# A change to a kernel

A Trainium2 kernel in raw Bass. Each change is traced through the code before it is run; then its result is given, and at the end why.

## The inputs

From the reference program:

~~~python
D_MODEL = 1024
BATCH = 1
SEQ = 256
DEPTH = 2
GRID_W = 64
CTX_LEN = 256
HEAD_DIM = 64
A_HEADS = 8
A_KV_HEADS = 2
A_WINDOW = 128
A_BLOCK = 128
B_HEADS = 8
NA_ROWS = 8
NA_COLS = 16
QA_W = A_HEADS * HEAD_DIM
KVA_W = A_KV_HEADS * HEAD_DIM
QKVB_W = B_HEADS * HEAD_DIM
EVEN_SPLITS = (QA_W, QA_W + KVA_W, QA_W + 2 * KVA_W, QA_W + 2 * KVA_W + QKVB_W, QA_W + 2 * KVA_W + 2 * QKVB_W)
EVEN_IN = QA_W + 2 * KVA_W + 3 * QKVB_W
EVEN_OUT = (A_HEADS + B_HEADS) * HEAD_DIM
C_HEADS = 16
C_Q_RANK = 384
C_KV_RANK = 256
C_NOPE = 64
C_ROPE = 32
C_V = 64
C_IN = C_Q_RANK + C_KV_RANK + C_ROPE
C_OUT = C_HEADS * C_V
Q_BLOCK = 128
D_FF = 4 * D_MODEL
N_EVEN = (DEPTH + 1) // 2
N_ODD = DEPTH // 2
ROPE_THETA = 10000.0
NORM_EPS = 1e-6
NEG_INF = -1e30
DEPTH_2 = 1
EPS = 1e-6
DN_HEADS = 4
DN_DK = 128
DN_DV = 128
DN_KEY = DN_HEADS * DN_DK
DN_VAL = DN_HEADS * DN_DV
DN_CONV = 3
CHUNK = 64
SC_WIDTH = 512
SC_CONV = 3
FN_GROUPS = 4
FN_GROUP_DIM = 128
N_BRANCH = 3
def setup_inputs(seed=0):
    out = dict(first_inputs(seed))
    for name, value in second_inputs(seed + 1).items():
        if name != "x":
            out[name + "_2"] = value
    return out
def setup_inputs(seed=0):
    import zlib
    import numpy as np
    out = dict(_drawn_inputs(seed))
    spreads = {}
    factors = {'norm_mix': 6.616,
     'a_q_norm': 8.0,
     'a_k_norm': 8.0,
     'a_sink': 8.0,
     'b_q_norm': 8.0,
     'b_k_norm': 8.0,
     'b_rpb': 8.0,
     'o_qa_norm': 8.0,
     'o_kva_norm': 6.375,
     'o_qn_nope': 8.0,
     'o_qn_rope': 8.0,
     'o_kn_nope': 8.0,
     'o_kn_rope': 8.0,
     'ctx_2': 52.552,
     'c_ctx_2': 64.0,
     'b_mod_2': 4.518,
     'norm1_g_2': 8.0,
     'dn_a_log_2': 3.57,
     'dn_dt_bias_2': 2.796,
     'dn_onorm_g_2': 200.0,
     'b_gate_2': 22.071,
     'norm2_g_2': 64.0,
     'final_g_2': 28.005,
     'w_fn_out_2': 5.574}
    for name, (base, spread) in spreads.items():
        noise = np.random.default_rng([zlib.crc32(name.encode()), seed]).standard_normal(out[name].shape)
        drawn = base * np.exp(spread * noise) if base else spread * noise
        out[name] = jnp.asarray(drawn.astype(out[name].dtype))
    for name, factor in factors.items():
        out[name] = (out[name] * factor).astype(out[name].dtype)
    return out
~~~

## The kernel

This version passes the check below. Parts that the changes do not touch are left out, as marked.

~~~python
from contextlib import ExitStack
import numpy as np
import concourse.bass as bass
from concourse import mybir
F32 = mybir.dt.float32
F32R = mybir.dt.float32r
ALU = mybir.AluOpType
ACT = mybir.ActivationFunctionType
AX = mybir.AxisListType
P = 128
D = 1024
DC = D // P
# ... lines 13 to 18 left out
HD = 64
EVEN_HEADS = 16
MLA_HEADS = 16
MLA_QK = 96
# ... lines 23 to 25 left out
DN_HEADS = 4
# ... lines 27 to 34 left out
    at, out = 0, {}
# ... lines 36 to 46 left out
SHARED, N_SHARED = columns([("ident", P), ("ones", P), ("eps", 1), ("stack", 2)])
C0, N_C0 = columns([("pair", P), ("rot", P), ("cos", LAT), ("sin", LAT), ("window", 2 * LAT), ("near", 2 * LAT)])
# ... lines 49 to 52 left out
def rope_tables(dims):
# ... lines 54 to 57 left out
    cos, sin = np.zeros((dims, LAT)), np.zeros((dims, LAT))
    swap = np.zeros((dims, dims))
    for part, pos in enumerate((t // GRID, t % GRID)):
        ang = pos[None, :].astype(np.float32) * inv[:, None].astype(np.float32)
        for second in range(2):
            rows = part * half + second * quarter + np.arange(quarter)
            cos[rows], sin[rows] = np.cos(ang), np.sin(ang)
# ... lines 65 to 67 left out
    return cos, sin, swap
def const_arrays():
    i, j = np.arange(P)[:, None], np.arange(P)[None, :]
    shared = np.zeros((P, N_SHARED), np.float32)
    shared[:, SHARED["ident"]] = i == j
# ... lines 73 to 77 left out
    cos, sin, swap = rope_tables(HD)
    c0[:, C0["cos"]], c0[:, C0["sin"]] = np.tile(cos, (2, 1)), np.tile(sin, (2, 1))
    c0[:, C0["rot"]] = np.kron(np.eye(2), swap).T
# ... lines 81 to 92 left out
    cos, sin, swap = rope_tables(32)
    c1[:64, C1["cos96"]] = 1.0
    c1[64:96, C1["cos96"]], c1[64:96, C1["sin96"]] = cos, sin
    rot = np.zeros((P, MLA_QK))
    rot[64:96, 64:96] = swap.T
    c1[:, C1["rot96"]] = rot
# ... lines 99 to 102 left out
    same = [i // s == j // s for s in LEVELS]
# ... lines 104 to 108 left out
    tok = np.concatenate([np.cos(ang), np.sin(ang)], 1) / 16.0
    c2[:, C2["dft_tok"]] = tok.reshape(2, P, 2 * LAT).transpose(1, 0, 2).reshape(P, 4 * LAT)
    ang = 2 * np.pi * ((i * j) % P) / P
    c2[:, C2["dft_cos"]], c2[:, C2["dft_nsin"]] = np.cos(ang) / P ** 0.5, -np.sin(ang) / P ** 0.5
    return {"shared": shared, "c0": c0, "c1": c1, "c2": c2}
WEIGHTS = {
# ... lines 115 to 117 left out
    "odd_in": (D, 512, 1), "odd_in_b": (D, 160, 1), "uq": (Q_RANK, 768, 2), "ukv": (KV_RANK, 1024, 2),
# ... lines 119 to 124 left out
def build(nc, dram, out):
    with ExitStack() as ctx:
# ... lines 127 to 129 left out
        def sem(name):
            if name not in sems:
                sems[name] = ctx.enter_context(nc.semaphore(name))
            return sems[name]
# ... lines 134 to 153 left out
        ident = shared[:, SHARED["ident"]]
# ... lines 155 to 183 left out
        prob = [take(TOK) for _ in range(4)]
        probT = [take(TOK) for _ in range(3)]
# ... lines 186 to 193 left out
        prob1 = [take(TOK) for _ in range(4)]
        probT1 = [take(TOK) for _ in range(3)]
# ... lines 196 to 225 left out
        kT = take(DN_HEADS, TOK)
        qT = take(DN_HEADS, LAT)
        vT = take(DN_HEADS, TOK)
# ... lines 229 to 237 left out
        beta, gl, G, tG, eG, eGL, eKD, nG, nbeG = (take(4, 8) for _ in range(9))
# ... lines 239 to 244 left out
        diagG, zA, zB, zC = slots(0, 2), slots(2, 2), slots(4, 2), work[:, 6 * 512:7 * 512]
# ... lines 246 to 249 left out
        Xb, VN, KD, BV, S = ([work[:, (2 * n + d) * 512:(2 * n + d + 1) * 512] for d in range(2)] for n in range(5))
# ... lines 251 to 263 left out
        def filled(eng, tag):
            b, _, n = groups[tag]
            eng.wait_ge(psum_filled[b], n + 1)
        def drained(eng, tag):
            b, n, _ = groups[tag]
            eng.wait_ge(psum_drained[b], n + 1)
# ... lines 270 to 307 left out
        ATT = {
            "even": dict(units=even_units(), scale=HD ** -0.5, prob=prob, probT=probT, width=TOK, lag=3),
# ... lines 310 to 316 left out
        def even_items():
            return [dict(tag=("even", i), rows=slice(0, P), w=TOK, mat=k0("pair"), scale=1.0,
                         outs=[(slice(0, P), par("gain_even")[:, i:i + 1], qk[:, i, :])]) for i in range(13)]
        def q_items():
            return [dict(tag=("uq", i), rows=slice(0, MLA_QK), w=LAT, mat=k1("mean96")[0:MLA_QK, :], scale=1.0,
# ... lines 322 to 327 left out
        def kr_items():
            return [dict(tag=("kr", 0), rows=slice(64, 96), w=TOK, mat=k1("mean96")[64:96, 64:96], scale=1.0,
                         outs=[(slice(64, 96), par("gain_kr")[64:96, :], krope[64:96, :])])]
        ITEMS = {"even": even_items(), "uq": q_items(), "uk": k_items(), "kr": kr_items()}
        ROPE = {
            "even": ([qk[:, c, 0:LAT] for c in (0, 1, 2, 3, 12)], slice(0, P), k0("rot"), k0("cos"), k0("sin"), rtmp,
                     [("even", c) for c in (0, 1, 2, 3, 12)]),
            "uq": ([q1[0:MLA_QK, i, :] for i in range(MLA_HEADS)], slice(0, MLA_QK), k1("rot96")[0:MLA_QK, :],
                   k1("cos96"), k1("sin96"), rtmp1, [("uq", i) for i in range(MLA_HEADS)]),
            "kr": ([krope[64:96, 0:LAT]], slice(64, 96), k1("rot96")[64:96, 64:96],
                   k1("cos96"), k1("sin96"), rtmp1, [("kr", 0)]),
# ... lines 339 to 344 left out
        def _(pe):
# ... lines 346 to 364 left out
            def take_block(name, blk):
# ... lines 366 to 368 left out
                rows, cols, _ = WEIGHTS[name]
# ... lines 370 to 391 left out
            def split_linear(name, blocks, hi, lo, width, tag, before=None):
                rows, cols, _ = WEIGHTS[name]
# ... lines 394 to 423 left out
            def ada_turn():
# ... lines 425 to 429 left out
                for mi in range(4):
# ... lines 431 to 434 left out
                    ins = nc.tensor.transpose(b[:, 2 * mi:2 * mi + 2], ada_row[0:2, 0, mi * P:(mi + 1) * P],
                                              ident[0:2, 0:2])
# ... lines 437 to 495 left out
            def rope(name, i):
                acts, rows, swap, _, _, _, src = ROPE[name]
                pe.wait_ge(sem(f"{name}_scaled"), src[i][1] + 1)
                t = (name, "rot", i)
                b = open_group(t)
                close(mm(b[rows, 0:LAT], swap, acts[i], start=True, stop=True), t)
            def attention(name):
# ... lines 503 to 505 left out
                for i in range(n + lag + 1):
                    if i < n:
# ... lines 508 to 511 left out
                        if u["bias"] is not None:
                            ins = mm(b[:, 0:LAT], ident, u["bias"], start=False, stop=True)
                        close(ins, t)
                    if name == "even" and i in ada_steps:
                        ada_part()
                    if lag <= i < n + lag:
# ... lines 518 to 522 left out
                        for kt in range(u["n"] // P):
                            ins = nc.tensor.transpose(b[:, kt * P:(kt + 1) * P],
                                                      a["prob"][j % 4][:, kt * P:(kt + 1) * P], ident)
# ... lines 526 to 537 left out
                    if name == "even" and i in ada_steps:
# ... lines 539 to 561 left out
            items = ITEMS["even"]
            for blk in range(3):
                w = take_block("even_in", blk)
                for mi in range(4):
                    i = blk * 4 + mi
                    product(("even", i), DC, lambda k: w[:, k, mi * P:(mi + 1) * P], lambda k: h[:, k, :],
                            before=h_ready("mix0") if i == 0 else None)
                    if mi == 3:
                        release_block(("even", i))
                    if i:
                        mean_of("even", i - 1)
            w = take_block("even_in_a", 0)
            product(("even", 12), DC, lambda k: w[:, k, 0:P], lambda k: h[:, k, :])
            mean_of("even", 11)
            for t in range(4):
                product(("va", t), DC, lambda k: h[:, k, t * P:(t + 1) * P], lambda k: w[:, k, P:2 * P], width=P)
                if t == 1:
                    mean_of("even", 12)
            release_block(("va", 3))
            w = take_block("even_in", 3)
            for t in range(4):
                product(("vb", t), DC, lambda k: h[:, k, t * P:(t + 1) * P], lambda k: w[:, k, :])
                rope("even", t)
            release_block(("vb", 3))
            rope("even", 4)
# ... lines 587 to 591 left out
            attention("even")
            linear("even_out", lambda k: h[:, k, :], TOK,
                   lambda k: drained(pe, ("even", "o", k)))
# ... lines 595 to 617 left out
            product(("kr", 0), DC, lambda k: w[:, k, P:P + 32], lambda k: h[:, k, :], rows=slice(64, 96))
            release_block(("kr", 0))
            mean_of("kr", 0)
            pe.wait_ge(sem("cq_scaled"), 3)
            for blk in range(2):
                w = take_block("uq", blk)
                for hi in range(8):
                    i = blk * 8 + hi
                    product(("uq", i), 3, lambda k: w[:, k, hi * MLA_QK:(hi + 1) * MLA_QK], lambda k: cq[:, k, :],
                            rows=slice(0, MLA_QK), width=LAT)
                    if hi == 7:
                        release_block(("uq", i))
                    if i:
                        mean_of("uq", i - 1)
                    if i >= 3:
                        rope("uq", i - 3)
            mean_of("uq", 15)
            rope("kr", 0)
            w = take_block("ukv", 0)
            pe.wait_ge(sem("ckv_scaled"), 2)
            for i in range(8):
                product(("uk", i), 2, lambda k: w[:, k, i * P:(i + 1) * P], lambda k: ckv[:, k, :])
                if i < 3:
                    rope("uq", 13 + i)
# ... lines 642 to 651 left out
            pe.wait_ge(sem("uq_roped"), MLA_HEADS)
# ... lines 653 to 670 left out
            def tokens_first(name, src, ready):
                for t in range(4):
                    pe.wait_ge(sem(ready), 4)
                    b = open_group((name, t))
                    for hd in range(DN_HEADS):
                        ins = nc.tensor.transpose(b[:, hd * P:(hd + 1) * P], src[:, hd, t * P:(t + 1) * P], ident)
# ... lines 677 to 702 left out
            for t in range(4):
                b = open_group(("G", t))
                mm(b[:, 0:4], k2("until0"), gl[:, t, 0:4], start=True, stop=True)
                mm(b[:, 4:8], k2("until1"), gl[:, t, 4:8], start=True, stop=True)
                close(mm(b[:, 8:16], ones, gl[:, t, :], start=True, stop=True), ("G", t))
# ... lines 708 to 717 left out
            def heads(tag, lhsT, rhs, which=None):
                b = open_group(tag, which)
                for hd in range(DN_HEADS):
                    ins = mm(b[:, hd * P:(hd + 1) * P], lhsT(hd), rhs(hd), start=True, stop=True)
                close(ins, tag)
            def hs(hd):
                return slice(hd * P, (hd + 1) * P)
            def level_products(n):
                li, t = divmod(n, 4)
                pe.wait_ge(sem("XR_ready"), n + 1)
                drained(pe, ("u", li, t))
                heads(("tt", li, t), lambda hd: XR[:, t, hs(hd)], lambda hd: ubuf[:, n % 2, hs(hd)])
                if li < len(LEVELS) - 1:
                    heads(("ti", li, t), lambda hd: ubuf[:, n % 2, hs(hd)], lambda hd: XR[:, t, hs(hd)])
            for n in range(8):
                t, d = divmod(n, 2)
                pe.wait_ge(sem("diag"), n + 1)
                b = open_group(("Gb", d, t))
                close(mm(b[:, :], ones, diagG[:, d, :], start=True, stop=True), ("Gb", d, t))
# ... lines 737 to 744 left out
            for li in range(len(LEVELS)):
                for t in range(4):
# ... lines 747 to 749 left out
                    heads(("u", li, t), lambda hd: lev[:, n % 3, hs(hd)], lambda hd: YR[:, n % 3, hs(hd)])
# ... lines 751 to 753 left out
            for s in range(4):
                for d in range(2):
                    t = SCAN[d][s]
                    n = 2 * s + d
                    if s:
                        drained(pe, ("S", d, s - 1))
                        heads(("ks", d, s), lambda hd: kT[:, hd, t * P:(t + 1) * P], lambda hd: S[d][:, hs(hd)])
                    if t < 2:
                        heads(("o1", d, s), lambda hd: qT[:, hd, t * P:(t + 1) * P], lambda hd: S[d][:, hs(hd)])
                    if s == 0:
                        pe.wait_ge(sem("TT_ready"), 8)
                for d in range(2):
# ... lines 766 to 768 left out
                    heads(("vn", d, s), lambda hd: TT[d][:, t, hs(hd)], lambda hd: Xb[d][:, hs(hd)])
                for d in range(2):
# ... lines 771 to 773 left out
                    if s < 3:
                        pe.wait_ge(sem("KD_ready"), n + 1)
                        heads(("S", d, s), lambda hd: KD[d][:, hs(hd)], lambda hd: VN[d][:, hs(hd)])
                    if t < 2:
                        heads(("o2", d, s), lambda hd: attnT[:, 2 * d + t, hs(hd)], lambda hd: VN[d][:, hs(hd)])
                if s < 3:
                    ada_step()
            for t in range(2):
                pe.wait_ge(sem("o_ready"), t + 1)
                b = open_group(("oT", t))
                for hd in range(DN_HEADS):
                    ins = nc.tensor.transpose(b[:, hs(hd)], otok[:, t, hs(hd)], ident)
# ... lines 786 to 812 left out
        def raw_part(q):
            n, at, size, _ = parts[q]
# ... lines 815 to 833 left out
        def _(sp):
            def load(dst, src, s):
                sp.dma_start(dst, src).then_inc(sem(s), 16)
            load(params[:, :], dram["params"], "consts_in")
            for n, (name, blk, tag) in enumerate(stream):
# ... lines 839 to 844 left out
                rows, cols, _ = WEIGHTS[name]
# ... lines 846 to 848 left out
        def _(act):
            A = nc.scalar.activation
            def load(dst, src, s):
                act.dma_start(dst, src).then_inc(sem(s), 16)
# ... lines 853 to 926 left out
            def mlp(name, width, func, end):
                ups = 0
                keep = HIDDEN_CHUNKS[name]
                total = sum(1 for s, _ in mlp_groups(name) if s == "up")
# ... lines 931 to 952 left out
            def attention(name):
# ... lines 954 to 956 left out
                for i in range(n + lag + 1):
                    if name == "even":
# ... lines 959 to 972 left out
                    if name == "even":
# ... lines 974 to 988 left out
            for i in range(13):
                item_square("even", i)
                if i:
                    item_root("even", i - 1)
            for t in range(4):
                copy_out(("va", t), v0[:, t, 512:640], P)
                if t == 1:
                    item_root("even", 12)
            for t in range(4):
                copy_out(("vb", t), v0[:, t, 0:512])
            attention("even")
# ... lines 1000 to 1019 left out
            item_square("kr", 0)
            drained(act, ("cq", 2))
            item_root("kr", 0)
            filled(act, ("kr", "mean", 0))
            for i in range(16):
                item_square("uq", i)
                if i == 1:
                    drained(act, ("kr", 0))
                    drained(act, ("ckv", 1))
                if i:
                    item_root("uq", i - 1)
            item_root("uq", 15)
            for i in range(8):
                if i == 0:
                    filled(act, ("uq", "mean", 15))
                item_square("uk", i)
                if i == 1:
                    drained(act, ("uq", 15))
# ... lines 1038 to 1069 left out
            for i in range(9):
                if i < 8:
                    src = kT[:, i, :] if i < 4 else qT[:, i - 4, :]
# ... lines 1073 to 1076 left out
                    A(sq[:, i % 2, 0:width], src, ACT.Square).then_inc(sem("l2_sq"), 1)
# ... lines 1078 to 1089 left out
            act.wait_ge(sem("G_parts"), 1)
            A(eG, G, ACT.Exp).then_inc(sem("G_exp"), 1)
# ... lines 1092 to 1100 left out
            for t in range(4):
                for d in range(2):
                    n = 2 * t + d
                    act.wait_ge(sem("zA"), n + 1)
                    for hd in range(DN_HEADS):
                        ins = A(zA[:, d, hd * P:(hd + 1) * P], zA[:, d, hd * P:(hd + 1) * P], ACT.Exp,
                                bias=G[:, t, 4 * d + hd:4 * d + hd + 1], scale=-1.0)
                    ins.then_inc(sem("decayA"), 1)
                    if t < 2:
                        act.wait_ge(sem("zB"), n + 1)
                        for hd in range(DN_HEADS):
# ... lines 1112 to 1118 left out
            for n in range(4 * len(LEVELS)):
                li, t = divmod(n, 4)
                if n >= 2:
                    pl, pt = divmod(n - 2, 4)
# ... lines 1123 to 1162 left out
        def _(dve):
            V = nc.vector
            count = [0]
            def link(ins):
                count[0] += 1
                ins.then_inc(sem("vector_chain"), 1)
                dve.wait_ge(sem("vector_chain"), count[0])
            ada = [0]
            def ada_turn():
# ... lines 1172 to 1176 left out
                V.tensor_tensor(mod[n][:, cols, :], bank(t)[:, 0:8].rearrange("p (m s) -> p m s", s=SIDES),
                                par(f"ada_b{n}").rearrange("p (m s) -> p m s", s=SIDES)[:, cols, :], ALU.add)\
                    .then_inc(free(t), 1)
            def ada_gains(n, at):
                for blk in range(4 + 6 * at):
                    drained(dve, ("adaT", n, blk))
                g = par(f"norms{n}").rearrange("p (m s) -> p m s", s=SIDES)
                link(V.scalar_tensor_tensor(out=gains[n][:, 8 * at:8 * at + 8, :],
                                            in0=mod[n][:, 8 + 24 * at:16 + 24 * at, :], scalar=1.0,
                                            in1=g[:, 8 * at:8 * at + 8, :], op0=ALU.add, op1=ALU.mult))
            def norm(name, width, n, at):
                drained(dve, (name, "ss"))
                link(V.reciprocal(root[:, 0, 0:width], root[:, 0, 0:width]))
                for c in range(DC):
                    for s in range(width // LAT):
                        cols = slice(s * LAT, (s + 1) * LAT)
                        V.scalar_tensor_tensor(out=h[:, c, cols], in0=x[:, c, cols],
                                               scalar=gains[n][:, at + c, s:s + 1], in1=root[:, 0, cols],
                                               op0=ALU.mult, op1=ALU.mult).then_inc(sem(f"{name}_m"), 1)
            def residual(name, n, at, width):
                for c in range(DC):
                    t = (name, c)
                    filled(dve, t)
                    for s in range(width // LAT):
                        cols = slice(s * LAT, (s + 1) * LAT)
                        ins = V.scalar_tensor_tensor(out=x[:, c, cols], in0=bank(t)[:, cols],
                                                     scalar=mod[n][:, at + c, s:s + 1], in1=x[:, c, cols],
                                                     op0=ALU.mult, op1=ALU.add)
                    ins.then_inc(free(t), 1)
            def item_scale(name, i):
                it = ITEMS[name][i]
                drained(dve, (name, "mean", i))
                r = root[it["rows"], i % 2, 0:it["w"]]
                link(V.reciprocal(r, r))
                for n, (rows, gain, dst) in enumerate(it["outs"]):
                    ins = V.scalar_tensor_tensor(out=dst, in0=bank(it["tag"])[rows, 0:it["w"]], scalar=gain,
                                                 in1=root[rows, i % 2, 0:it["w"]], op0=ALU.mult, op1=ALU.mult)
                    ins.then_inc(sem(f"{name}_part"), 1)
                dve.wait_ge(sem(f"{name}_part"), (i + 1) * len(it["outs"]))
                V.engine_nop().then_inc(sem(f"{name}_scaled"), 1)
                V.engine_nop().then_inc(free(it["tag"]), 1)
            def rope(name, i):
# ... lines 1219 to 1231 stand in the diff
                sinks = [0]
                lag = a["lag"]
                for i in range(n + lag + 2):
                    if name == "even":
                        if i - 1 in ada_ends[1:]:
                            ada_turn()
                    if i < n:
                        u = units[i]
                        t = (name, "s", i)
                        filled(dve, t)
                        link(V.reduce_max(stat[:, 0, i:i + 1], bank(t)[:, 0:u["n"]], AX.X))
                        if u["sink"] is None:
                            ins = V.tensor_scalar(stat[:, 1, i:i + 1], stat[:, 0, i:i + 1], -a["scale"], None, ALU.mult)
                        else:
                            ins = V.tensor_scalar(stat[:, 1, i:i + 1], stat[:, 0, i:i + 1], -a["scale"],
                                                  nsink[:, u["sink"]:u["sink"] + 1], ALU.mult, ALU.min)
                        ins.then_inc(sem(f"{name}_nb"), 1)
                    if name == "even":
                        split_until(ada_parts_by(i, 1))
                    if 1 <= i < n + 1:
                        j = i - 1
                        u = units[j]
                        drained(dve, (name, "s", j))
                        if u["sink"] is not None:
                            sinks[0] += 1
                            dve.wait_ge(sem("sink_exp"), sinks[0])
                            link(V.tensor_tensor(stat[:, 2, j:j + 1], stat[:, 2, j:j + 1], stat[:, 3, j:j + 1], ALU.add))
                        link(V.reciprocal(stat[:, 2, j:j + 1], stat[:, 2, j:j + 1]))
                        pr = a["prob"][j % 4][:, 0:u["n"]]
                        V.tensor_scalar(pr, pr, stat[:, 2, j:j + 1], None, ALU.mult).then_inc(sem(f"{name}_p"), 1)
                    if name == "even":
                        split_until(ada_parts_by(i, 2))
                    if i >= lag + 2 and units[i - lag - 2]["last"]:
                        c = units[i - lag - 2]["c"]
                        dve.wait_ge(sem(f"{name}_pv"), i - lag - 1)
                        V.tensor_copy(h[:, c, 0:a["width"]], bank((name, "o", c))[:, 0:a["width"]])\
# ... lines 1268 to 1277 left out
            def split_norm(name, width, n, at):
# ... lines 1279 to 1281 left out
                for c in range(DC + 1):
# ... lines 1283 to 1290 left out
                    if c:
                        for s in range(sides):
                            cols = slice(s * LAT, (s + 1) * LAT)
                            dve.wait_ge(sem(f"{name}_hi"), (c - 1) * sides + s + 1)
                            ins = V.scalar_tensor_tensor(out=h_lo[:, c - 1, cols], in0=sq[:, (c - 1) % 2, cols],
                                                         scalar=mod[n][:, at + c - 1, s:s + 1],
                                                         in1=h_hi[:, c - 1, cols].bitcast(F32),
                                                         op0=ALU.add, op1=ALU.subtract)
# ... lines 1299 to 1301 left out
            def mlp(name, width, end, n):
                total = sum(1 for s, _ in mlp_groups(name) if s == "up")
# ... lines 1304 to 1309 left out
                for step, i in mlp_groups(name):
                    if step == "up":
# ... lines 1312 to 1321 left out
                        V.engine_nop().then_inc(sem(f"{name}_full"), 1)
# ... lines 1323 to 1326 left out
                    else:
# ... lines 1328 to 1330 left out
                        for s in range(width // LAT):
                            cols = slice(s * LAT, (s + 1) * LAT)
                            ins = V.scalar_tensor_tensor(out=x[:, i % 8, cols], in0=bank(t)[:, cols],
                                                         scalar=mod[n][:, 40 + i % 8, s:s + 1], in1=x[:, i % 8, cols],
                                                         op0=ALU.mult, op1=ALU.add)
# ... lines 1336 to 1343 left out
            for _ in range(ADA_START):
                ada_turn()
            ada_gains(0, 0)
            dve.wait_ge(sem("x_in"), 32)
            norm("mix0", TOK, 0, 0)
            dve.wait_ge(sem("near_in"), 16)
            link(V.tensor_scalar(nsink, par("sink"), -1.0, None, ALU.mult))
            for hd in range(8):
                ins = V.scalar_tensor_tensor(out=near[:, hd, :], in0=near[:, hd, :], scalar=HD ** 0.5,
                                             in1=k0("near"), op0=ALU.mult, op1=ALU.add)
            link(ins)
            V.engine_nop().then_inc(sem("near_ready"), 1)
            for i in range(13):
                item_scale("even", i)
            for i in range(5):
                rope("even", i)
            attention("even")
            residual("even_out", 0, 16, TOK)
            ada_turn()
            ada_gains(0, 1)
            split_until(split[0] + PARTS - 1)
            split_norm("mlp0", TOK, 0, 24)
            mlp("mlp0", TOK, parts_before("mlp_down0"), 0)
            ada_turn()
            ada_gains(1, 0)
            dve.wait_ge(sem("c1_in"), 16)
            norm("mix1", TOK, 1, 0)
            for at, (name, n, width, dst) in enumerate((("cq", 3, LAT, cq), ("ckv", 2, TOK, ckv))):
                drained(dve, (name, "ss"))
                link(V.reciprocal(root[:, at, 0:width], root[:, at, 0:width]))
                for i in range(n):
                    t = (name, i)
                    link(V.scalar_tensor_tensor(out=dst[:, i, :], in0=bank(t)[:, 0:width],
                                                scalar=par(f"gain_{name}")[:, i:i + 1], in1=root[:, at, 0:width],
                                                op0=ALU.mult, op1=ALU.mult))
                    V.engine_nop().then_inc(free(t), 1)
                    V.engine_nop().then_inc(sem(f"{name}_scaled"), 1)
            item_scale("kr", 0)
            for i in range(16):
# ... lines 1383 to 1390 stand in the diff
            c1_done = None
            attention("odd")
            residual("odd_out", 1, 16, LAT)
            ada_turn()
            ada_gains(1, 1)
            split_until(split[0] + PARTS - 1)
            split_norm("mlp1", LAT, 1, 24)
            mlp("mlp1", LAT, parts_before("mlp_down1"), 1)
            ada_turn()
            ada_gains(2, 0)
            dve.wait_ge(sem("c2_in"), 16)
            dve.wait_ge(sem("ctx2_in"), 16)
            norm("mix2", TOK, 2, 0)
            for t in range(4):
                filled(dve, ("ba", t))
                V.tensor_copy(gsum[:, t, :], bank(("ba", t))[:, 0:16]).then_inc(free(("ba", t)), 1)
                drained(dve, ("ba", t))
                link(V.tensor_tensor(dtmp[:, 0, t, :], gsum[:, t, 8:16], par("dt_bias"), ALU.add))
            link(V.tensor_scalar(dtmp[:, 2], dtmp[:, 0], -1.0, None, ALU.mult))
            link(V.tensor_tensor(dtmp[:, 1], dtmp[:, 0], dtmp[:, 2], ALU.max))
            V.tensor_scalar(dtmp[:, 0], dtmp[:, 0], 0.0, None, ALU.max).then_inc(sem("ba_dt"), 1)
            dve.wait_ge(sem("ba_dt"), 1)
            dve.wait_ge(sem("gate_parts"), 3)
            link(V.tensor_tensor(dtmp[:, 0], dtmp[:, 0], dtmp[:, 2], ALU.add))
            for t in range(4):
                link(V.scalar_tensor_tensor(out=gl[:, t, :], in0=dtmp[:, 0, t, :], scalar=-1.0,
                                            in1=decay[:, 0:8], op0=ALU.mult, op1=ALU.mult))
            V.engine_nop().then_inc(sem("g_ready"), 1)
            def conv3(dst, src, taps, width, first):
                link(first(dst[:, 0:width], src[:, 0:width], taps[:, 1:2]))
                for tap, d0, s0 in ((0, 1, 0), (2, 0, 1)):
                    o = dst[:, 0:LAT].rearrange("p (r c) -> p r c", c=GRID)[:, :, d0:d0 + GRID - 1]
                    i = src[:, 0:LAT].rearrange("p (r c) -> p r c", c=GRID)[:, :, s0:s0 + GRID - 1]
                    ins = V.scalar_tensor_tensor(out=o, in0=i, scalar=taps[:, tap:tap + 1], in1=o,
                                                 op0=ALU.mult, op1=ALU.add)
                    if width == TOK:
                        o = dst[:, LAT + d0:TOK - 1 + d0]
                        i = src[:, LAT + s0:TOK - 1 + s0]
                        link(ins)
                        ins = V.scalar_tensor_tensor(out=o, in0=i, scalar=taps[:, tap:tap + 1], in1=o,
                                                     op0=ALU.mult, op1=ALU.add)
# ... lines 1432 to 1435 left out
            for i in range(12):
# ... lines 1437 to 1443 left out
                V.engine_nop().then_inc(sem("conv"), 1)
                V.engine_nop().then_inc(free(t), 1)
            sc_taps = par("conv_sc").rearrange("p (c t) -> p c t", t=3)
            def short_conv(i):
                filled(dve, ("sx", i))
                drained(dve, ("scc", i))
                V.tensor_tensor(sc_tmp[:, 0, :], bank(("sx", i))[:, 0:LAT], scx[:, i, :], ALU.mult)\
                    .then_inc(free(("sx", i)), 1)
                drained(dve, ("sx", i))
                conv3(sc_tmp[:, 1, :], sc_tmp[:, 0, :], sc_taps[:, i, :], LAT, scaled)
                link(V.tensor_copy(scx[:, i, :], sc_tmp[:, 1, :]))
            def short_gate(i):
                drained(dve, ("sb", i))
                link(V.tensor_tensor(scx[:, i, :], scx[:, i, :], scb[:, i, :], ALU.mult))
                V.engine_nop().then_inc(sem("sc_ready"), 1)
            for i in range(8):
                name = "k" if i < 4 else "q"
                width = TOK if i < 4 else LAT
                drained(dve, ("l2", i))
                link(V.reciprocal(root[:, i % 2, 0:width], root[:, i % 2, 0:width]))
                a = kT[:, i, :] if i < 4 else qT[:, i - 4, :]
                V.scalar_tensor_tensor(out=a, in0=a, scalar=1.0 if i < 4 else P ** -0.5, in1=root[:, i % 2, 0:width],
                                       op0=ALU.mult, op1=ALU.mult).then_inc(sem(f"{name}_unit"), 1)
            for t in range(4):
                filled(dve, ("G", t))
                V.tensor_copy(gsum[:, t, :], bank(("G", t))[:, 0:16]).then_inc(free(("G", t)), 1)
                drained(dve, ("G", t))
            V.tensor_copy(G, gsum[:, :, 0:8])
            link(V.tensor_copy(tG, gsum[:, :, 8:16]))
            link(V.tensor_scalar(nG, G, -1.0, None, ALU.mult))
            link(V.tensor_tensor(dtmp[:, 0], tG, G, ALU.subtract))
            V.engine_nop().then_inc(sem("G_parts"), 1)
            dve.wait_ge(sem("G_exp"), 3)
            dve.wait_ge(sem("gate_parts"), 3)
            link(V.tensor_tensor(nbeG, beta, eG, ALU.mult))
            link(V.tensor_scalar(nbeG, nbeG, -1.0, None, ALU.mult))
            def hs(hd):
                return slice(hd * P, (hd + 1) * P)
            def by_head(a):
# ... lines 1483 to 1496 stand in the diff
                filled(dve, tg)
                link(V.tensor_tensor(by_head(zA[:, d, :]), by_head(bank(tg)[:, :]), spread(k2(f"off{d}")), ALU.add))
                V.engine_nop().then_inc(sem("zA"), 1)
                if t < 2:
                    link(V.tensor_tensor(by_head(zB[:, d, :]), by_head(bank(tg)[:, :]), spread(k2(f"offT{d}")),
                                         ALU.subtract))
                    V.engine_nop().then_inc(sem("zB"), 1)
                V.engine_nop().then_inc(free(tg), 1)
            def decayed(n):
                t, d = divmod(n, 2)
                tk, tq = ("kk", t), ("qk", t)
                filled(dve, tk)
                dve.wait_ge(sem("decayA"), n + 1)
                dst = Amat[:, t, :] if d == 0 else zC
                for hd in range(DN_HEADS):
                    ins = V.scalar_tensor_tensor(out=dst[:, hs(hd)], in0=bank(tk)[:, hs(hd)],
                                                 scalar=beta[:, t, 4 * d + hd:4 * d + hd + 1], in1=zA[:, d, hs(hd)],
                                                 op0=ALU.mult, op1=ALU.mult)
                link(ins)
                if d:
                    V.engine_nop().then_inc(free(tk), 1)
                    V.tensor_tensor(Amat[:, t, :], Amat[:, t, :], zC, ALU.add).then_inc(sem("A_ready"), 1)
                    dve.wait_ge(sem("A_ready"), t + 1)
                if t < 2:
                    filled(dve, tq)
                    dve.wait_ge(sem("decayB"), n + 1)
# ... lines 1523 to 1538 stand in the diff
                filled(dve, ("tt", li, t))
                V.tensor_tensor(Y[:, t, :], Y[:, t, :], bank(("tt", li, t))[:, :], ALU.subtract)\
                    .then_inc(free(("tt", li, t)), 1)
                if li < len(LEVELS) - 1:
                    filled(dve, ("ti", li, t))
                    dve.wait_ge(sem("XR_ready"), n + 1)
                    V.tensor_tensor(X[:, t, :], X[:, t, :], bank(("ti", li, t))[:, :], ALU.subtract)\
                        .then_inc(free(("ti", li, t)), 1)
            dve.wait_ge(sem("inv_start"), 4)
            for n in range(4 * len(LEVELS)):
                li, t = divmod(n, 4)
                if n >= 3:
                    filled(dve, ("u", *divmod(n - 3, 4)))
                if li:
                    drained(dve, ("tt", li - 1, t))
                V.tensor_tensor(by_head(YR[:, n % 3, :]), by_head(Y[:, t, :]),
                                spread(k2("within")[:, li * P:(li + 1) * P]), ALU.mult).then_inc(sem("YR_ready"), 1)
                if n >= 3:
                    take_off(n - 3)
            for n in range(4 * len(LEVELS) - 3, 4 * len(LEVELS)):
                take_off(n)
            dve.wait_ge(sem("lev_ready"), 4 * len(LEVELS))
            dve.wait_ge(sem("XR_ready"), 4 * len(LEVELS))
            for t in range(4):
                drained(dve, ("tt", len(LEVELS) - 1, t))
                for d in range(2):
                    V.tensor_tensor(by_head(TT[d][:, t, :]), by_head(Y[:, t, :]), spread(k2(f"until{d}")), ALU.mult)\
                        .then_inc(sem("TT_ready"), 1)
            for s in range(4):
                for d in range(2):
                    t = SCAN[d][s]
                    def col(a, hd):
                        return a[:, t, 4 * d + hd:4 * d + hd + 1]
                    if s:
                        filled(dve, ("vn", d, s - 1))
                        filled(dve, ("S", d, s - 1))
# ... lines 1575 to 1577 left out
                    for hd in range(DN_HEADS):
                        ins = V.tensor_scalar(dst[:, hs(hd)], vtok[t][:, hd // 2, (hd % 2) * P:(hd % 2 + 1) * P],
                                              col(beta, hd), None, ALU.mult)
                    link(ins)
                    if s == 0:
                        V.engine_nop().then_inc(sem("X_ready"), 1)
                    if s < 3:
                        for hd in range(DN_HEADS):
                            ins = V.tensor_scalar(KD[d][:, hs(hd)], ktok[:, t, hs(hd)], col(eKD, hd), None, ALU.mult)
                        link(ins)
                        V.engine_nop().then_inc(sem("KD_ready"), 1)
                if s:
                    for d in range(2):
                        t = SCAN[d][s]
                        filled(dve, ("ks", d, s))
                        for hd in range(DN_HEADS):
                            ins = V.scalar_tensor_tensor(out=Xb[d][:, hs(hd)], in0=bank(("ks", d, s))[:, hs(hd)],
                                                         scalar=col(nbeG, hd), in1=BV[d][:, hs(hd)],
                                                         op0=ALU.mult, op1=ALU.add)
                        link(ins)
                        V.engine_nop().then_inc(free(("ks", d, s)), 1)
                        V.engine_nop().then_inc(sem("X_ready"), 1)
                for d in range(2):
                    t = SCAN[d][s]
                    if t < 2:
                        filled(dve, ("o1", d, s))
                        for hd in range(DN_HEADS):
                            ins = V.scalar_tensor_tensor(out=otok[:, t, hs(hd)], in0=bank(("o1", d, s))[:, hs(hd)],
                                                         scalar=col(eG, hd), in1=otok[:, t, hs(hd)],
                                                         op0=ALU.mult, op1=ALU.add)
                        link(ins)
                        V.engine_nop().then_inc(free(("o1", d, s)), 1)
                for d in range(2):
                    t = SCAN[d][s]
                    if s < 3:
                        filled(dve, ("S", d, s))
                        for hd in range(DN_HEADS):
                            if s == 0:
                                ins = V.tensor_copy(S[d][:, hs(hd)], bank(("S", d, s))[:, hs(hd)])
                            else:
                                ins = V.scalar_tensor_tensor(out=S[d][:, hs(hd)], in0=S[d][:, hs(hd)],
                                                             scalar=col(eGL, hd), in1=bank(("S", d, s))[:, hs(hd)],
                                                             op0=ALU.mult, op1=ALU.add)
                        link(ins)
                        V.engine_nop().then_inc(free(("S", d, s)), 1)
                    if t < 2:
                        filled(dve, ("o2", d, s))
                        link(V.tensor_tensor(otok[:, t, :], otok[:, t, :], bank(("o2", d, s))[:, :], ALU.add))
                        V.engine_nop().then_inc(free(("o2", d, s)), 1)
                if s < 3:
                    ada_turn()
            V.engine_nop().then_inc(sem("o_ready"), 1)
            V.engine_nop().then_inc(sem("o_ready"), 1)
            for t in range(2):
                filled(dve, ("oT", t))
                V.tensor_copy(onT[:, :, t * P:(t + 1) * P], by_head(bank(("oT", t))[:, :])).then_inc(free(("oT", t)), 1)
            for i in range(4):
                drained(dve, ("on", i))
                r = root[:, i % 2, 0:LAT]
                link(V.reciprocal(r, r))
                link(V.tensor_tensor(r, r, zs[:, i, :], ALU.mult))
                V.scalar_tensor_tensor(out=onT[:, i, :], in0=onT[:, i, :], scalar=par("onorm"), in1=r,
                                       op0=ALU.mult, op1=ALU.mult).then_inc(sem("on_ready"), 1)
            for at, name in ((8, "sc_out"), (16, "fn_out"), (0, "dn_out")):
                for c in range(DC):
                    t = (name, c)
                    filled(dve, t)
                    drained(dve, ("gate", at + c))
                    V.tensor_tensor(gates[:, at + c, :], gates[:, at + c, :], bank(t)[:, 0:LAT], ALU.mult)\
                        .then_inc(free(t), 1)
                    if name == "dn_out":
                        drained(dve, t)
                        drained(dve, ("fn_out", c))
                        drained(dve, ("sc_out", c))
                        link(V.tensor_tensor(merged[:, c, :], gates[:, c, :], gates[:, 8 + c, :], ALU.add))
                        V.tensor_tensor(merged[:, c, :], merged[:, c, :], gates[:, 16 + c, :], ALU.add)\
                            .then_inc(sem("merged_ready"), 1)
            residual("o2", 2, 16, LAT)
            ada_gains(2, 1)
            split_until(split[0] + PARTS - 1)
            split_norm("ffn", LAT, 2, 24)
            ada_turn()
            mlp("ffn", LAT, parts_before("ffn_out"), 2)
            drained(dve, ("final", "ss"))
            link(V.reciprocal(root[:, 0, 0:LAT], root[:, 0, 0:LAT]))
            for c in range(DC):
                V.scalar_tensor_tensor(out=h[:, c, 0:LAT], in0=x[:, c, 0:LAT], scalar=par("final_g")[:, c:c + 1],
# ... lines 1665 to 1670 stand in the diff
            drained(pool, ("vt", 3))
            for t in range(4):
                for hd in range(DN_HEADS):
                    nc.gpsimd.tensor_copy(X[:, t, hd * P:(hd + 1) * P], ident)
                    ins = nc.gpsimd.tensor_copy(Y[:, t, hd * P:(hd + 1) * P], ident)
                ins.then_inc(sem("inv_start"), 1)
            pool.wait_ge(sem("inv_start"), 4)
            def by_head(a):
# ... lines 1679 to 1684 stand in the diff
                if n >= 3:
                    filled(pool, ("u", *divmod(n - 3, 4)))
                nc.gpsimd.tensor_tensor(by_head(lev[:, n % 3, :]), by_head(Amat[:, t, :]), spread("between", li), ALU.mult)\
                    .then_inc(sem("lev_ready"), 1)
            drained(pool, ("f2", 3))
            pool.wait_ge(sem("sc_ready"), 1)
            level_part(0)
            for n in range(4 * len(LEVELS)):
                li, t = divmod(n, 4)
                if n < 4 * len(LEVELS) - 1:
                    level_part(n + 1)
                if li == 0:
                    pool.wait_ge(sem("A_ready"), 4)
                else:
                    drained(pool, ("ti", li - 1, t))
                nc.gpsimd.tensor_tensor(by_head(XR[:, t, :]), by_head(X[:, t, :]), spread("within", li), ALU.mult)\
                    .then_inc(sem("XR_ready"), 1)
def kernel(**inputs):
    import concourse.bacc as bacc
    from concourse.bass_utils import run_bass_kernel_spmd
    a = {k: np.ascontiguousarray(np.asarray(v)) for k, v in inputs.items()}
    def feature_major(t):
        return t.T.reshape(-1, P, t.shape[0]).transpose(1, 0, 2)
    def column(v):
        return v.reshape(-1, P).T
    def rows(v):
        return np.broadcast_to(v.reshape(1, -1), (P, v.size))
    def twice(v):
        return np.repeat(column(v), 2, axis=1)
    def pack(w, cols):
        k, n = w.shape
        return w.reshape(k // P, P, n // cols, cols).transpose(2, 1, 0, 3).reshape(n // cols, P, -1)
    def pack_split(w, cols):
        k, n = w.shape
        return w.reshape(k // P, P, n // cols, cols // P, P).transpose(2, 1, 3, 0, 4).reshape(n // cols, P, -1)
    def sides(u, v):
# ... lines 1721 to 1724 left out
    w = {
# ... lines 1726 to 1731 left out
        "uq": pack(a["o_w_uq"][0], 768),
# ... lines 1733 to 1782 left out
~~~

## The check

Each version is built for the chip and then run in the instruction-level simulator with its race detector on. The run must end, and the outputs must be finite and agree with the reference within bounds. A version can fail by a data race, a semaphore race, a deadlock, NaN or inf, wrong values, a read of memory that it has not written, or a refusal by the build. The simulator fills memory that was never written with NaN and refuses most reads of bytes that still belong to an earlier tile.

## Change 1, to the kernel above

~~~diff
--- before.py
+++ after.py
@@ -1219,13 +1219,10 @@
                 acts, rows, _, cos, sin, tmp, src = ROPE[name]
                 t = (name, "rot", i)
                 filled(dve, t)
+                if i >= 2:
+                    dve.wait_ge(sem(f"{name}_roped"), i - 1)
                 V.tensor_tensor(tmp[rows, i % 2, :], bank(t)[rows, 0:LAT], sin[rows, :], ALU.mult)\
                     .then_inc(free(t), 1)
-                dve.wait_ge(sem(f"{name}_scaled"), src[i][1] + 1)
-                link(V.tensor_tensor(acts[i], acts[i], cos[rows, :], ALU.mult))
-                drained(dve, t)
-                V.tensor_tensor(acts[i], acts[i], tmp[rows, i % 2, :], ALU.add).then_inc(sem(f"{name}_roped"), 1)
-                dve.wait_ge(sem(f"{name}_roped"), i + 1)
             def attention(name):
                 a = ATT[name]
                 units, n = a["units"], len(a["units"])
@@ -1383,8 +1380,11 @@
                 item_scale("uq", i)
                 if i >= 3:
                     rope("uq", i - 3)
+            dve.wait_ge(sem("uq_roped"), 13)
             rope("kr", 0)
             for i in range(8):
+                if i == 1:
+                    dve.wait_ge(sem("kr_roped"), 1)
                 if i < 3:
                     rope("uq", 13 + i)
                 item_scale("uk", i)
@@ -1483,14 +1483,6 @@
                 return a.rearrange("p (h c) -> p h c", c=P)
             def spread(m):
                 return m.unsqueeze(1).to_broadcast([P, DN_HEADS, P])
-            def diagonal(n):
-                t, d = divmod(n, 2)
-                if t:
-                    filled(dve, ("Gb", d, t - 1))
-                for hd in range(DN_HEADS):
-                    ins = V.tensor_scalar(diagG[:, d, hs(hd)], ident, G[:, t, 4 * d + hd:4 * d + hd + 1], None, ALU.mult)
-                link(ins)
-                V.engine_nop().then_inc(sem("diag"), 1)
             def masked_sums(n):
                 t, d = divmod(n, 2)
                 tg = ("Gb", d, t)
@@ -1523,16 +1515,12 @@
                     link(V.tensor_tensor(attnT[:, 2 * d + t, :], bank(tq)[:, :], zB[:, d, :], ALU.mult))
                     if d:
                         V.engine_nop().then_inc(free(tq), 1)
-            diagonal(0)
             for n in range(9):
-                if n < 7:
-                    diagonal(n + 1)
                 if n < 8:
                     masked_sums(n)
                 if n:
                     decayed(n - 1)
-                if n < 8:
-                    (short_conv if n < 4 else short_gate)(n % 4)
+                    (short_conv if n < 5 else short_gate)((n - 1) % 4)
             link(V.memset(otok[:, :, :], 0.0))
             def take_off(n):
                 li, t = divmod(n, 4)
@@ -1665,6 +1653,23 @@
                                        in1=root[:, 0, 0:LAT], op0=ALU.mult, op1=ALU.mult).then_inc(sem("result"), 1)
         @block.gpsimd
         def _(pool):
+            def rope(name, i):
+                acts, rows, _, cos, _, tmp, src = ROPE[name]
+                t = (name, "rot", i)
+                filled(pool, t)
+                pool.wait_ge(sem(f"{name}_scaled"), src[i][1] + 1)
+                nc.gpsimd.tensor_tensor(acts[i], acts[i], cos[rows, :], ALU.mult).then_inc(sem(f"{name}_cos"), 1)
+                pool.wait_ge(sem(f"{name}_cos"), i + 1)
+                drained(pool, t)
+                nc.gpsimd.tensor_tensor(acts[i], acts[i], tmp[rows, i % 2, :], ALU.add)\
+                    .then_inc(sem(f"{name}_roped"), 1)
+            for i in range(5):
+                rope("even", i)
+            for i in range(13):
+                rope("uq", i)
+            rope("kr", 0)
+            for i in range(13, 16):
+                rope("uq", i)
             pool.wait_ge(sem("kr_roped"), 1)
             for hd in range(MLA_HEADS):
                 nc.gpsimd.tensor_copy(k1h[64:96, hd, :], krope[64:96, :]).then_inc(sem("kr_copied"), 1)
@@ -1679,6 +1684,14 @@
                 return a.rearrange("p (h c) -> p h c", c=P)
             def spread(name, li):
                 return k2(name)[:, li * P:(li + 1) * P].unsqueeze(1).to_broadcast([P, DN_HEADS, P])
+            pool.wait_ge(sem("G_parts"), 1)
+            for n in range(8):
+                t, d = divmod(n, 2)
+                if t:
+                    filled(pool, ("Gb", d, t - 1))
+                nc.gpsimd.tensor_tensor(by_head(diagG[:, d, :]), ident.unsqueeze(1).to_broadcast([P, DN_HEADS, P]),
+                                        G[:, t, 4 * d:4 * d + 4].unsqueeze(2).to_broadcast([P, DN_HEADS, P]),
+                                        ALU.mult).then_inc(sem("diag"), 1)
             def level_part(n):
                 li, t = divmod(n, 4)
                 pool.wait_ge(sem("A_ready"), t + 1)
~~~

### Trace

1. The diff, hunk by hunk.
- Hunk 1, vector `rope`: gains `wait_ge({name}_roped, i - 1)` for i >= 2 and keeps the sin product from bank `(name, "rot", i)` into `tmp[rows, i % 2]`. It loses the `_scaled` wait, the cos product, `drained`, the add and the `_roped` wait.
- Hunk 2, vector stream: adds `uq_roped >= 13` before `rope("kr", 0)`, and `kr_roped >= 1` at i == 1. Both concern `rtmp1`.
- Hunk 3: `diagonal` is removed from vector (`diagG`, `diag`).
- Hunk 4: `diagonal` calls go; `short_conv` and `short_gate` move to one trip later (`scx`, `sc_tmp`, `sc_ready`).
- Hunk 5: gpsimd gets `rope`, with new semaphores `{name}_cos`, and now increments `{name}_roped`.
- Hunk 6: gpsimd writes `diagG[:, d, :]` and increments `diag`, after `G_parts >= 1`.

2. Operand legality. The gpsimd instructions name `acts[i]`, `cos`, `tmp`, `diagG`, `ident` and `G`; none is `bank(t)`, and `filled(pool, t)` is only a semaphore wait. The Trainium skill (PSUM — Partial Sum Buffer) bars GpSimd from PSUM, and the bank read stays on vector. All three operands of each rope instruction use the same `rows`. In hunk 6 both inputs broadcast to [128, 4, 128], the shape of `by_head(diagG[:, d, :])`, with dim 0 as the partition dim. Element (p, h, c) is `ident[p, c] * G[p, t, 4d + h]`, as in the removed `diagonal`.

3. One gpsimd rope trip. Is the in-place cos product ordered after the matmul that reads `acts[i]`? `filled(pool, t)` waits for the close of `mm(b[rows, 0:LAT], swap, acts[i])`, so yes. The `_scaled` wait orders it after `item_scale`. The add waits on `_cos >= i + 1` and on `drained(pool, t)`, whose increment rides on the vector instruction that writes `tmp`. The names count separately: `uq_cos` runs 1 to 13, `kr_cos` reaches 1, and `uq_cos` continues at 14 for i = 13. Each threshold is met only by trip i.

4. `tmp` slot reuse within one name. Trip i writes slot i % 2, last read by gpsimd add i - 2, which raises `_roped` to i - 1. At i = 2 vector waits for 1 (add 0, slot 0). At i = 4 of even it waits for 3 (add 2), and at i = 12 of uq for 11 (add 10). These match.

5. `rtmp1` shared by kr and uq. Vector order after the 16-trip loop: `uq_roped >= 13`, `rope("kr", 0)` (slot 0, rows 64:96), `rope("uq", 13)` (slot 1), `kr_roped >= 1`, `rope("uq", 14)` (slot 0), `rope("uq", 15)` (slot 1).
- The kr write follows add 12, the last reader of slot 0, through the wait for 13.
- Trip 13 waits for 12, which is add 11, the last reader of slot 1.
- Trip 14 overwrites rows 64:96 of slot 0, which the kr add reads; `kr_roped >= 1` closes that.
- Trip 15 waits for 14, which is add 13.

6. Is there a cycle among the rope waits? Gpsimd trip 12 needs the PE `rope("uq", 12)`, issued at i = 15 before `rope("kr", 0)`, and the vector sin product 12, issued before the wait for 13. The kr trip needs nothing on vector after `rope("kr", 0)`, which precedes `kr_roped >= 1`. PE, vector and gpsimd all run 0 to 12, kr, 13 to 15, so no wait points forward.

7. Waits that leave the vector queue. Before the change vector finished each add before going on, so every later vector increment implied roped data. Now `attention("even")` and `attention("odd")` start on vector while gpsimd may still write `qk` or `q1`. The PE holds `pe.wait_ge(sem("uq_roped"), MLA_HEADS)`, which 16 gpsimd adds meet, and gpsimd holds `kr_roped >= 1` before copying `krope`. The PE lines 587 to 591, between `rope("even", 4)` and `attention("even")`, are left out, so the matching even wait is not confirmed. Whether `rtmp` shares bytes with `prob` or `stat` is also left out. The first vector write in `attention` follows `filled(dve, (name, "s", 0))`, which lies behind those PE waits.

8. First write of `diagG`. `diagG` is `slots(0, 2)`, and the `take` lists show memory handed out phase by phase. The removed `diagonal(0)` ran on vector after `G_exp >= 3`, `gate_parts >= 3` and the two `nbeG` links. The gpsimd write runs after `G_parts >= 1`, `drained(pool, ("vt", 3))` and `inv_start >= 4`. `G_parts` is raised on vector after the `kT`/`qT` scaling loop and the `G` copies, so all earlier vector work is behind it. On vector only waits for scalar work and the `nbeG` products are skipped, and they name `eG`, `beta` and `nbeG`, which come from `take(4, 8)`. `G` is written by an unlinked `tensor_copy`, but later links precede `G_parts`. The definition of `slots` is left out.

9. `diagG` reuse. Trip n writes slot d = n % 2. At n = 2 (t = 1, d = 0) `filled(pool, ("Gb", 0, 0))` waits for the matmul that read slot 0. At n = 7 it waits for `("Gb", 1, 2)`. The PE waits `diag >= n + 1`, raised by the writing instruction itself, with gpsimd as sole incrementer; eight increments meet eight waits. Trips 0 and 1 write disjoint slots. The loop needs only PE groups `Gb`, whose banks vector frees in `masked_sums` without waiting on later gpsimd work; `sc_ready` and `A_ready` are waited on after the loop.

10. Shifted short convolution. `decayed(n - 1)` is indented under `if n:`, and the new line shares that indentation. n = 1 to 4 give `short_conv(0..3)`; n = 5 to 8 give `short_gate(0..3)` through (n - 1) % 4 = 0 to 3. All eight calls remain, in order. Is `free(("sx", i))` now too late? It comes after `masked_sums(i + 1)` and `decayed(i)`, which need PE groups `Gb` n = i + 1, `kk` and `qk`. The old order issued `short_conv(i)` after `masked_sums(i)`. A cycle would need one of those groups to open on the bank of `("sx", i)`. The bank assignment and the PE position of `sx` are left out. The first `sc_ready` moves from trip 4 to trip 5; its printed waiter is gpsimd before `level_part(0)`, and no vector instruction in trips 0 to 5 waits on `lev_ready`.

11. Weighing. No printed line shows a fault. The riskiest new access is the vector write of `rtmp1` slot 0 in `rope("uq", 14)` against the gpsimd kr add, closed by `dve.wait_ge(sem("kr_roped"), 1)`. The open places are the first `diagG` write against earlier users of `slots(0, 2)`, the bank of `("sx", i)` and the even-layer PE wait, all resting on lines left out. The forecast is a pass, with a data race as the likeliest alternative and a deadlock after it.

Verdict before the run: it passes the check (chance of passing: 64 in 100).

### Result

The version failed with a data race.

~~~text
RaceCondition: Serialization hazard (Pool instruction with Q7 core 4 reading SBUF partitions 64-79 then Pool instruction with Q7 core 0 reading SBUF partitions 64-79): the earlier instruction is Pool instruction #41 and engine Pool is only synchronized with Pool instructions through #40 when the current instruction issues; two Q7 cores both reading, or both writing, the same 16 SBUF partitions at the same time can corrupt data and hang the Pool engine (seen on trn2 hardware). Make the Pool engine wait for the earlier instruction's completion before it issues the current one.
Earlier instruction:
I-18234 :  PL TensorTensor wait:S[psum_drained1]>=60 out=[dt.float32@slab_set+7168:[[28396, 96], [1, 256]]] in=[dt.float32@slab_set+7168:[[28396, 96], [1, 256]], dt.float32@slab_set+26368:[[28396, 96], [1, 256]]] op=AluOpType.add  update:S[uq_roped]++1
Current instruction:
I-18237 :  PL TensorTensor wait:S[kr_scaled]>=1 out=[dt.float32@slab_set+1839616:[[28396, 32], [1, 256]]] in=[dt.float32@slab_set+1839616:[[28396, 32], [1, 256]], dt.float32@consts_set+247872:[[3840, 32], [1, 256]]] op=AluOpType.mult  update:S[kr_cos]++1
~~~

## Trying a fix

The earlier instruction is the gpsimd add of `rope("uq", 12)`, Pool #41: it covers 96 partitions from partition 0 and raises `uq_roped`, so core 4 reads partitions 64-79. The current one is the cos product of `rope("kr", 0)`: rows 64:96 start at partition 64, so core 0 reads them. Its wait on `kr_scaled` says nothing of add 12, and the Pool is synchronized only through #40, the cos product awaited by `uq_cos`. Hunk 5's kr call after the uq loop set this off. The repair must wait for completion at each change of start partition. The same slip stands after the kr add, before `rope("uq", 13)`, and before the `k1h[64:96, hd, :]` copies, which wait only for `kr_roped` and not for the last uq add. Waits on `uq_roped` 13, `kr_roped` 1 and `uq_roped` `MLA_HEADS` cure all three and keep the order.

~~~diff
--- before.py
+++ after.py
@@ -1668,8 +1668,10 @@
             for i in range(13):
                 rope("uq", i)
+            pool.wait_ge(sem("uq_roped"), 13)
             rope("kr", 0)
+            pool.wait_ge(sem("kr_roped"), 1)
             for i in range(13, 16):
                 rope("uq", i)
-            pool.wait_ge(sem("kr_roped"), 1)
+            pool.wait_ge(sem("uq_roped"), MLA_HEADS)
             for hd in range(MLA_HEADS):
                 nc.gpsimd.tensor_copy(k1h[64:96, hd, :], krope[64:96, :]).then_inc(sem("kr_copied"), 1)
~~~

Each wait names increments of gpsimd adds already issued, so none can form a cycle: 13 adds precede the kr product, one kr add precedes trip 13, and 16 precede the `k1h` copies. The single `kr_roped` wait also orders `krope` before those copies. Even and uq trips all start at partition 0 and keep their cores. The remaining risk is a hidden fault later on: the first `diagG` write over `slots(0, 2)`, or the delayed `sx` bank release. A pass is more likely than not. Chance of passing: 68 in 100.

The patched version passed the check.

The pass confirms that the three waits clear the reported hazard and that the checker finds no further fault; the patched version was not run on a chip. It cures the fault: every change between start partitions 0 and 64 in the rope stream and before the `k1h` copies now follows completion. It gives up overlap between neighbouring gpsimd instructions at those three points. The second and third waits were not tested alone.

## Why change 1 failed

The deciding rule comes from the simulator's message, which reports corruption and hangs on trn2: two Q7 cores must not both read, or both write, the same 16 partitions at one time, whichever tensors they name. The Trainium skill (GPSIMD Engine Reference) agrees that consecutive Pool instructions are no barrier between cores. Before the change these lines ran on vector, which has no Q7 cores, and each trip ended in a `_roped` wait.

The trace in hindsight. No step compared the start partitions of neighbours on the gpsimd queue across trips. Step 2 noted "All three operands of each rope instruction use the same `rows`" and stopped inside one instruction. Step 3 ordered "One gpsimd rope trip" only. Step 1 listed the lost `_roped` wait, and no step saw that the gpsimd copy lacks it.

Step 5 followed the kr and uq trips through the bytes of `rtmp1`, but its waits are on vector and do not hold gpsimd before its kr cos product. `ROPE` prints `slice(0, MLA_QK)` for uq and `slice(64, 96)` for kr, so the printed lines were enough to see the start partition move.

Step 7's "gpsimd holds `kr_roped >= 1` before copying `krope`" orders the data but not the last uq add just ahead of the copy. The counts in steps 3 to 5, 9 and 10 hold. Step 11's "No printed line shows a fault" is false.

To carry over. When work moves to gpsimd, list the partition ranges that each compute instruction reads and writes, and compare them with those of every earlier one that may still be running, across trips and helpers. Where two reads or two writes overlap but start at different partitions, check that a wait, direct or through another engine, puts the later instruction after the earlier one's completion, even when they touch different tensors.
